# A change to a kernel

A Trainium2 kernel in Tile. Each change is traced through the code before it is run; then its result is given, and at the end why.

## The inputs

From the reference program:

~~~python
D_MODEL = 1024
BATCH = 1
SEQ = 512
DEPTH = 1
HEAD_DIM = 64
NA_HEADS = 8
NB_HEADS = 8
NB_KV_HEADS = 2
GRID_W = 64
NA_KH_MAX = 8
NA_KW = 16
WIN = 128
BLOCK = 128
ROPE_THETA = 10000.0
D_FF = 2816
EPS = 1e-6
WIDTH_A = NA_HEADS * HEAD_DIM
WIDTH_BQ = NB_HEADS * HEAD_DIM
WIDTH_BKV = NB_KV_HEADS * HEAD_DIM
D_IN = 3 * WIDTH_A + WIDTH_BQ + 2 * WIDTH_BKV + 2 * D_MODEL
SPLITS = (WIDTH_A, 2 * WIDTH_A, 3 * WIDTH_A,
          3 * WIDTH_A + WIDTH_BQ,
          3 * WIDTH_A + WIDTH_BQ + WIDTH_BKV,
          3 * WIDTH_A + WIDTH_BQ + 2 * WIDTH_BKV,
          3 * WIDTH_A + WIDTH_BQ + 2 * WIDTH_BKV + D_MODEL)
DEPTH_2 = 2
N_MIXERS = 2
CONV_K = 4
M_INNER = 2 * D_MODEL
M_HEADS = 4
M_DV = M_INNER // M_HEADS
M_DK = M_DV // 2
M_CHUNK = 64
R_WIDTH = 3 * D_MODEL // 2
R_BLOCKS = 8
R_BS = R_WIDTH // R_BLOCKS
LRU_C = 8.0
N_A = (DEPTH_2 + 1) // 2
N_B = DEPTH_2 // 2
_drawn_inputs = setup_inputs
def setup_inputs(seed=0):
    out = dict(first_inputs(seed))
    for name, value in second_inputs(seed + 1).items():
        if name != "x":
            out[name + "_2"] = value
    return out
def setup_inputs(seed=0):
    import zlib
    import numpy as np
    out = dict(_drawn_inputs(seed))
    spreads = {}
    factors = {'ffn1_norm': 3.975,
     'mix_norm': 8.0,
     'na_rpb': 5.038,
     'sink_logit': 8.0,
     'ffn2_norm': 4.755,
     'm_conv_b_2': 3.162,
     'm_b_i_2': 64.0,
     'm_skip_2': 3.59,
     'r_b_a_2': 55.734,
     'r_b_x_2': 29.102,
     'm_norm_w_2': 3.101}
    for name, (base, spread) in spreads.items():
        noise = np.random.default_rng([zlib.crc32(name.encode()), seed]).standard_normal(out[name].shape)
        drawn = base * np.exp(spread * noise) if base else spread * noise
        out[name] = __import__('jax').numpy.asarray(drawn.astype(out[name].dtype))
    for name, factor in factors.items():
        out[name] = (out[name] * factor).astype(out[name].dtype)
    return out
~~~

## The kernel

This version passes the check below. Parts that the changes do not touch are left out, as marked.

~~~python
from contextlib import ExitStack
import concourse.bass as bass
import concourse.tile as tile
from concourse import mybir
from concourse.masks import make_identity
from concourse._compat import with_exitstack
F32 = mybir.dt.float32
F32R = mybir.dt.float32r
AF = mybir.ActivationFunctionType
ALU = mybir.AluOpType
PSUM = bass.MemoryType.PSUM
P = 128
T = 512
D = 1024
KD = D // P
FF = 2816
KF = FF // P
EPS = 1e-6
NEG = -1e30
BIG = 3e38
WU = 1024
BOOST = 75
EVAC = 100
VEC = {}
_n = 0
for _name, _w in (
    ("g1", 8), ("gm", 8), ("g2", 8), ("gf", 8), ("l0", 8), ("l1", 8), ("fin", 8),
    ("mcw", 64), ("mcb", 16), ("mnw", 16), ("msk", 16),
    ("rcw", 48), ("rcb", 12), ("rba", 12), ("rbx", 12), ("lam", 12),
    ("sink", 8), ("bi", 1), ("bf", 1),
):
    VEC[_name] = (_n, _w)
    _n += _w
NVEC = _n
PAD = 478
@with_exitstack
def kernel_body(ctx: ExitStack, tc: tile.TileContext, a, out):
    nc = tc.nc
    V, S, G, PE = nc.vector, nc.scalar, nc.gpsimd, nc.tensor
    cp = ctx.enter_context(tc.tile_pool(name="cp", bufs=1))
    op = ctx.enter_context(tc.tile_pool(name="op", bufs=1))
    ap = ctx.enter_context(tc.tile_pool(name="ap", bufs=40))
    wp = ctx.enter_context(tc.tile_pool(name="wp", bufs=5))
    sp = ctx.enter_context(tc.tile_pool(name="sp", bufs=32))
    hp = ctx.enter_context(tc.tile_pool(name="hp", bufs=KD))
    rp = ctx.enter_context(tc.tile_pool(name="rp", bufs=2))
    xp = ctx.enter_context(tc.tile_pool(name="xp", bufs=18))
    vp = ctx.enter_context(tc.tile_pool(name="vp", bufs=5))
    pp = ctx.enter_context(tc.tile_pool(name="pp", bufs=4, space=PSUM))
    qp = ctx.enter_context(tc.tile_pool(name="qp", bufs=4, space=PSUM))
    def act_tile(dt=F32):
        return ap.tile([P, T], dt, tag="act", name="act")
    def bank():
        return pp.tile([P, T], F32, tag="bank", name="bank")
    def ctile(dt=F32):
        return xp.tile([P, T], dt, tag="chain", name="chain")
    def cbank():
        return qp.tile([P, T], F32, tag="cbank", name="cbank")
    def small(n):
        return sp.tile([P, 16], F32, tag="small", name="small")[:, :n]
    def f(t):
        return t.bitcast(F32)
    vec = cp.tile([P, NVEC + PAD], F32, tag="vec", name="vec")
    S.dma_start(vec[:, :NVEC], a["vec"])
    def vc(name, i=0, n=None):
        o, w = VEC[name]
        return vec[:, o + i : o + i + (1 if n is None else n)]
    ident = cp.tile([P, P], F32, tag="ident", name="ident")
    make_identity(nc, ident)
    ones = op.tile([P, T], F32, tag="ones", name="ones")
    V.memset(ones, 1.0)
    warm = cp.tile([P, 1], F32, tag="warm", name="warm")
    S.activation(warm, ones[:, :1], AF.Tanh)
    mhalf = cp.tile([P, 16], F32, tag="mhalf", name="mhalf")
    G.memset(mhalf, -0.5)
    def wload(src, cols=WU):
        with tc.high_priority(offset=BOOST):
            raw = wp.tile([P, WU], F32, tag="raw", name="raw", bufs=3)
            nc.sync.dma_start(raw[:, :cols], src)
            hi = wp.tile([P, WU], F32R, tag="hi", name="hi")
            S.copy(hi[:, :cols], raw[:, :cols])
            lo = wp.tile([P, WU], F32R, tag="lo", name="lo")
            V.tensor_tensor(lo[:, :cols], raw[:, :cols], f(hi[:, :cols]), op=ALU.subtract)
        return hi, lo
    with tc.high_priority(offset=1000):
        first = [wload(a["gu1"][0])]
    h = []
    for k in range(KD):
        t = hp.tile([P, T], F32, tag="h", name="h")
        with tc.high_priority(offset=1000):
            nc.sync.dma_start(t, a["xT"][k * P : (k + 1) * P, :])
        h.append(t)
    def mm3(ps, st, mv, start, stop):
        PE.matmul(ps, st[0], mv[0], start=start, stop=False)
        PE.matmul(ps, st[0], mv[1], start=False, stop=False)
        PE.matmul(ps, st[1], mv[0], start=False, stop=stop)
    def cut(pair, sl):
        return pair[0][:, sl], pair[1][:, sl]
    def split(x, mk=act_tile):
        hi = mk(F32R)
        S.copy(hi, x)
        lo = mk(F32R)
        V.tensor_tensor(lo, x, f(hi), op=ALU.subtract)
        return hi, lo
    def rowcol(t):
        return t.rearrange("p (r c) -> p r c", c=64)
    def colrow(t):
        return t.rearrange("p (c r) -> p r c", r=8)
    def operand(x, gain, perm=False):
        xs = []
        for k in range(KD):
            hi, lo = act_tile(F32R), act_tile(F32R)
            xi, hv, lv = (rowcol(x[k]), colrow(hi), colrow(lo)) if perm else (x[k], hi, lo)
            with tc.high_priority(offset=200):
                S.activation(hv, xi, AF.Copy, scale=gain[:, k : k + 1])
                V.scalar_tensor_tensor(lv, xi, gain[:, k : k + 1], f(hv), op0=ALU.mult, op1=ALU.subtract)
            xs.append((hi, lo))
        return xs
    def group(w, xs, ps=None, start=True, stop=True, base=0):
        if ps is None:
            ps = bank()
        n = len(xs)
        for k in range(n):
            c = (base + k) * P
            mm3(ps, cut(w, slice(c, c + P)), xs[k], start and k == 0, stop and k == n - 1)
        return ps
    def sumsq(x, perm=False, gain=None, fuse=False):
        acc = None
        for k in range(KD):
            sq = ctile()
            S.activation(sq, x[k], AF.Square, scale=1.0 if gain is None else gain[:, k : k + 1])
            if k == KD - 1:
                if fuse:
                    break
                t = ctile() if perm else sq
                v = (colrow(t), rowcol(sq), rowcol(acc)) if perm else (t, sq, acc)
                V.tensor_tensor(*v, op=ALU.add)
                sq = t
            elif k:
                V.tensor_tensor(sq, sq, acc, op=ALU.add)
            acc = sq
        ps = cbank()
        for b in range(4):
            c = slice(b * P, (b + 1) * P)
            PE.matmul(ps[:, b : b + 1], acc[:, c], ones[:, :1], start=True, stop=not fuse)
            if fuse:
                PE.matmul(ps[:, b : b + 1], sq[:, c], ones[:, :1], start=False, stop=True)
        return ps[:, :4]
    def rstd(ms):
        rs = small(4)
        V.tensor_scalar(rs, ms, 1.0 / D, EPS, op0=ALU.mult, op1=ALU.add)
        G.tensor_tensor(rs, rs, mhalf[:, :4], op=ALU.pow)
        return rs
    def rows(rs):
        ps = cbank()
        for b in range(4):
            PE.transpose(ps[:, b * P : (b + 1) * P], rs[:, b : b + 1].to_broadcast([P, P]), ident)
        rb = rp.tile([P, T], F32, tag="rb", name="rb")
        V.tensor_copy(rb, ps)
        return rb
    def stats(x, perm=False):
        rs = rstd(sumsq(x, perm))
        return rs, rows(rs)
    def silu2(ps, rb):
        g = act_tile()
        with tc.high_priority(offset=EVAC):
            V.tensor_tensor(g, ps, rb, op=ALU.mult)
        th = act_tile()
        S.activation(th, g, AF.Tanh, scale=0.5)
        s = act_tile()
        V.scalar_tensor_tensor(s, th, 1.0, g, op0=ALU.add, op1=ALU.mult)
        return s
    def ffn(x, gain, gu, dn, pre=None):
        xs = operand(x, gain)
        pre = pre or [wload(gu[0])]
        pre = [group(pre[n] if n < len(pre) else wload(gu[n]), xs, (bank if n < 2 else cbank)()) for n in range(4)]
        _, rb = stats(x)
        for k0 in range(0, KF, 8):
            k1 = min(KF, k0 + 8)
            pr = []
            for j in range(k0, k1):
                pg, pu = pre[2 * j : 2 * j + 2] if j < 2 else [group(wload(gu[2 * j + i]), xs) for i in range(2)]
                s = silu2(pg, rb)
                u = act_tile()
                with tc.high_priority(offset=EVAC):
                    V.tensor_tensor(u, pu, rb, op=ALU.mult)
                V.tensor_tensor(u, u, s, op=ALU.mult)
                pr.append(split(u))
            for o in range(KD):
                w = wload(dn[o][:, k0 * P : k1 * P], (k1 - k0) * P)
                ps = group(w, pr)
                with tc.high_priority(offset=EVAC):
                    V.scalar_tensor_tensor(x[o], ps, 0.25, x[o], op0=ALU.mult, op1=ALU.add)
    ffn(h, vc("g1", 0, 8), a["gu1"], a["dn1"], first)
    def mixer(x):
        xs = operand(x, vc("gm", 0, 8), perm=True)
        win = a["win"]
        pre = [group(wload(win[4 * (n % 2) + n // 2]), xs, (bank if n < 2 else cbank)()) for n in range(4)]
        rs, rb = stats(x, perm=True)
        def q_group(i):
            ps = pre[2 * i] if i < 2 else group(wload(win[i]), xs)
            t = act_tile()
            with tc.high_priority(offset=EVAC):
                V.scalar_tensor_tensor(t, ps, 0.125, rb, op0=ALU.mult, op1=ALU.mult)
            return t
        def k_group(i):
            ps = pre[2 * i + 1] if i < 2 else group(wload(win[4 + i]), xs)
            t = act_tile()
            with tc.high_priority(offset=EVAC):
                V.tensor_tensor(t, ps, rb, op=ALU.mult)
            return t
        def v_groups():
            vps = [bank() for _ in range(4)]
            for kk in range(4):
                w = wload(win[8 + kk])
                for b in range(4):
                    for j in range(2):
                        k = 2 * kk + j
                        mm3(vps[b], cut(xs[k], slice(b * P, b * P + P)), cut(w, slice(j * T, (j + 1) * T)),
                            k == 0, k == KD - 1)
            for b in range(4):
                t = vp.tile([P, T + 32], F32, tag="v", name="v")
                with tc.high_priority(offset=EVAC):
                    S.activation(t[:, :T], vps[b], AF.Copy, scale=rs[:, b : b + 1])
                va.append(t)
        rope_t = {}
        def rope_tables():
            for i in range(2):
                t = act_tile()
                S.dma_start(t, a["rope"][i])
                rope_t[i] = t
        def rope(ps, scale):
            t = act_tile()
            with tc.high_priority(offset=EVAC):
                V.scalar_tensor_tensor(rowcol(t), colrow(ps), scale, colrow(rb), op0=ALU.mult, op1=ALU.mult)
            r = act_tile()
            for q in range(4):
                s = q ^ 1
                nc.sync.dma_start(r[32 * q : 32 * q + 32, :], t[32 * s : 32 * s + 32, :])
            V.tensor_tensor(t, t, rope_t[0], op=ALU.mult)
            V.tensor_tensor(r, r, rope_t[1], op=ALU.mult)
            V.tensor_tensor(t, t, r, op=ALU.add)
            return t
        def kb_group():
            rope_tables()
            bk.append(rope(group(wload(win[16]), xs), 1.0))
        def qb_group(i):
            bq.append(rope(group(wload(win[12 + i]), xs), 0.125))
        def vb_group():
            ps = group(wload(win[17]), xs)
            t = act_tile()
            with tc.high_priority(offset=EVAC):
                V.tensor_tensor(rowcol(t), colrow(ps), colrow(rb), op=ALU.mult)
            pv = bank()
            for b in range(4):
                PE.transpose(pv[:, b * P : (b + 1) * P], t[:, b * P : (b + 1) * P], ident)
            vb = act_tile()
            S.copy(vb, pv)
            bv.append(vb)
        def gate(i):
            ps = group(wload(win[i]), xs)
            g = act_tile()
            with tc.high_priority(offset=EVAC):
                V.tensor_tensor(g, ps, rb, op=ALU.mult)
            S.activation(g, g, AF.Tanh, scale=0.5)
            return g
        def branch(br, o2, gts, y):
            w = wload(br[o2])
            for j in range(2):
                ps = group(w, y, base=4 * j)
                g = gts[2 * o2 + j]
                with tc.high_priority(offset=EVAC):
                    V.scalar_tensor_tensor(g, g, 1.0, ps, op0=ALU.add, op1=ALU.mult)
        def softmax(ps, n, e, bt, nm, sm, i, init):
            sx = ctile()
            V.tensor_tensor_reduce(sx[:, :n], ps, bt, scale=-1.0, scalar=init, op0=ALU.add, op1=ALU.min,
                                   accum_out=nm[:, i : i + 1])
            S.activation(e, sx[:, :n], AF.Exp, bias=nm[:, i : i + 1], scale=-1.0, accum_out=sm[:, i : i + 1])
        qc, kc, va, bk, bq, bv, ga, gb, ya, yb = ([] for _ in range(10))
        bias = {}
        def bias_tile(i):
            if i not in bias:
                bias[i] = ctile()
                S.dma_start(bias[i], a["bias"][i])
        def na_scores(i, hf):
            bias_tile(i)
            if hf:
                bias_tile(4 + i // 2)
            wid = (256, 256) if hf == 0 else (256, 128)
            pss = [cbank() for _ in range(2)]
            ros = [slice(64 * e, 64 * e + 64) for e in range(2)]
            for j in range(2):
                b = 2 * hf + j
                for e, ro in enumerate(ros):
                    pj = pss[e][:, 256 * j : 256 * j + wid[j]]
                    if b < 3:
                        PE.matmul(pj, qc[i][ro, 64 + 128 * b : 192 + 128 * b], kc[i][ro, 128 * b : 128 * b + 256],
                                  start=True, stop=True)
                    else:
                        PE.matmul(pj[0:64], qc[i][ro, 0:64], kc[i][ro, 0:128], start=True, stop=True)
                        PE.matmul(pj[64:128], qc[i][ro, 448:512], kc[i][ro, 384:512], start=True, stop=True)
            pms = []
            for e, ps in enumerate(pss):
                nm, sm, rc = small(2), small(2), small(2)
                pm = ctile()
                for j in range(2):
                    if 2 * hf + j < 3:
                        bt = bias[i][:, e * 256 : e * 256 + 256]
                    else:
                        bt = bias[4 + i // 2][:, (2 * (i % 2) + e) * 128 : (2 * (i % 2) + e) * 128 + 128]
                    c = slice(256 * j, 256 * j + wid[j])
                    softmax(ps[:, c], wid[j], pm[:, c], bt, nm, sm, j, BIG)
                V.reciprocal(rc, sm)
                for j in range(2):
                    c = slice(256 * j, 256 * j + wid[j])
                    V.tensor_scalar(pm[:, c], pm[:, c], rc[:, j : j + 1], None, op0=ALU.mult)
                pms.append(pm)
            return pms, sum(wid)
        def na_values(i, hf, po, pms, tot):
            ptcs = []
            for e, pm in enumerate(pms):
                pt = (cbank, bank)[e]()
                for c in range(0, tot, P):
                    PE.transpose(pt[:, c : c + P], pm[:, c : c + P], ident)
                ptc = ctile()
                S.copy(ptc[:, :tot], pt[:, :tot])
                ptcs.append(ptc)
            for j in range(2):
                b = 2 * hf + j
                for kb in range(2):
                    for e, ptc in enumerate(ptcs):
                        ro = slice(64 * e, 64 * e + 64)
                        hd = slice((2 * i + e) * 64, (2 * i + e) * 64 + 64)
                        if b < 3:
                            c = 256 * j + kb * P
                            PE.matmul(po[ro, 64 + 128 * b : 192 + 128 * b], va[b + kb][:, hd], ptc[:, c : c + P],
                                      start=kb == 0, stop=kb == 1)
                        elif kb == 0:
                            PE.matmul(po[ro, 0:64], va[0][:, hd], ptc[:, 256:320], start=True, stop=True)
                        else:
                            PE.matmul(po[ro, 448:512], va[3][:, hd], ptc[:, 320:384], start=True, stop=True)
        mask, nsink = [], []
        def gqa_consts():
            m = ctile()
            G.memset(m[:, :384], 0.0)
            G.affine_select(m[:, 0:128], m[:, 0:128], pattern=[[1, 128]], compare_op=ALU.is_ge, fill=NEG,
                            base=0, channel_multiplier=-1)
            G.affine_select(m[:, 256:384], m[:, 256:384], pattern=[[-1, 128]], compare_op=ALU.is_ge, fill=NEG,
                            base=0, channel_multiplier=1)
            mask.append(m)
            t = cp.tile([P, 8], F32, tag="nsink", name="nsink")
            V.tensor_scalar(t, vc("sink", 0, 8), -1.0, None, op0=ALU.mult)
            nsink.append(t)
        def gqa_scores(nb, fills):
            b0, b1 = max(0, nb - 1), min(4, nb + 2)
            n = (b1 - b0) * P
            mo = (b0 - nb + 1) * P
            ros = [slice(64 * g, 64 * g + 64) for g in range(2)]
            nms, sms = ([small(4) for _ in range(2)] for _ in range(2))
            es = ([], [])
            for i in range(4):
                pss = [cbank() for _ in range(2)]
                for ps, ro in zip(pss, ros):
                    PE.matmul(ps[:, :n], bq[i][ro, nb * P : nb * P + P], bk[0][ro, b0 * P : b1 * P],
                              start=True, stop=True)
                for g, ps in enumerate(pss):
                    e = ctile()
                    softmax(ps[:, :n], n, e[:, :n], mask[0][:, mo : mo + n], nms[g], sms[g], i,
                            nsink[0][:, 4 * g + i : 4 * g + i + 1])
# ... lines 370 to 381 left out
        def gqa_values(nb, po, es):
            b0, b1 = max(0, nb - 1), min(4, nb + 2)
            for kb in range(b0, b1):
                ptcs = []
# ... lines 386 to 396 left out
        def gqa_out(nb, po):
            if not yb:
                yb.extend((act_tile(F32R), act_tile(F32R)) for _ in range(4))
            for i in range(4):
                hv, lv = (colrow(z)[:, 2 * nb : 2 * nb + 2, :] for z in yb[i])
                pi = rowcol(po)[:, 2 * i : 2 * i + 2, :]
                S.copy(hv, pi)
                V.tensor_tensor(lv, pi, f(hv), op=ALU.subtract)
        def add_gate(lst, i):
            lst.append(gate(i))
# ... lines 407 to 418 left out
        def fills(n=1):
            for _ in range(n):
                if fill:
                    fill.pop()()
        its = [(i, hf) for i in range(4) for hf in range(2)]
# ... lines 424 to 449 left out
        mg = []
        for o in range(KD):
            V.tensor_tensor(ga[o], ga[o], gb[o], op=ALU.add)
            mg.append(split(ga[o]))
        for o in range(KD):
            ps = group(wload(a["wout"][o]), mg)
            with tc.high_priority(offset=EVAC):
                V.scalar_tensor_tensor(rowcol(x[o]), colrow(ps), 0.5, rowcol(x[o]), op0=ALU.mult, op1=ALU.add)
    mixer(h)
    ffn(h, vc("g2", 0, 8), a["gu2"], a["dn2"])
    def mlstm(x):
        g0 = small(8)
        V.tensor_tensor(g0, vc("gf", 0, 8), vc("l0", 0, 8), op=ALU.mult)
        xs = operand(x, g0)
        psf = group(wload(a["mif"]), xs, cbank())
        pre = [group(wload(a["mh"][0][j]), xs) for j in range(2)]
        s1 = sumsq(x)
        s2 = sumsq(x, gain=vc("gf", 0, 8))
        rs1 = rstd(s1)
        ms = small(4)
        V.tensor_tensor(ms, rs1, rs1, op=ALU.mult)
        V.tensor_tensor(ms, ms, s2, op=ALU.mult)
        rs = rstd(ms)
        V.tensor_tensor(rs, rs, rs1, op=ALU.mult)
        rsh = small(4)
        V.tensor_scalar(rsh, rs, 0.5, None, op0=ALU.mult)
        rb = rows(rs)
        nwh = cp.tile([P, 16], F32, tag="nwh", name="nwh")
        V.tensor_scalar(nwh, vc("mnw", 0, 16), 0.5, None, op0=ALU.mult)
        skq = cp.tile([P, 16], F32, tag="skq", name="skq")
        V.tensor_scalar(skq, vc("msk", 0, 16), 0.25, None, op0=ALU.mult)
        R = slice(0, 4)
        gT, em, cT = (cp.tile([P, 16], F32, tag=n, name=n) for n in ("gT", "em", "cT"))
        def row():
            return ctile()[R, :]
        def gate_rows():
            it, ft = row(), row()
            V.tensor_tensor(it, psf[0:4, :], rb[0:4, :], op=ALU.mult)
            V.tensor_scalar(it, it, vc("bi")[R], None, op0=ALU.add)
            V.tensor_tensor(ft, psf[32:36, :], rb[32:36, :], op=ALU.mult)
            V.tensor_scalar(ft, ft, vc("bf")[R], None, op0=ALU.add)
            ps = cbank()
            for b in range(4):
                PE.transpose(ps[:, 4 * b : 4 * b + 4], ft[:, b * P : (b + 1) * P], ident[R, R])
            fT, t = small(16), small(16)
            V.tensor_copy(fT, ps[:, :16])
            V.scalar_tensor_tensor(t, fT, -1.0, fT, op0=ALU.mult, op1=ALU.max)
            S.activation(t, t, AF.Exp, scale=-1.0)
            l = log1p(t, lambda: small(16))
            V.scalar_tensor_tensor(fT, fT, 0.0, l, op0=ALU.min, op1=ALU.subtract)
            ps = cbank()
            for b in range(4):
                PE.transpose(ps[R, b * P : (b + 1) * P], fT[:, 4 * b : 4 * b + 4], ident)
            ct, gt, cm = row(), row(), row()
            V.tensor_tensor_scan(ct, ones[R, :], ps[R, :], 0.0, op0=ALU.mult, op1=ALU.add)
            V.tensor_tensor(gt, it, ct, op=ALU.subtract)
            V.tensor_tensor_scan(cm, ones[R, :], gt, 0.0, op0=ALU.mult, op1=ALU.max)
            V.tensor_tensor(ct, ct, cm, op=ALU.add)
            ps = cbank()
            for i, t in enumerate((gt, ct, cm)):
                for b in range(4):
                    c = 16 * i + 4 * b
                    PE.transpose(ps[:, c : c + 4], t[:, b * P : (b + 1) * P], ident[R, R])
            V.tensor_copy(gT, ps[:, 0:16])
            S.activation(em, ps[:, 16:32], AF.Exp, scale=-1.0)
            V.tensor_copy(cT, ps[:, 32:48])
        def residual():
            rb1 = rows(rs1)
            for k in range(KD):
                V.scalar_tensor_tensor(x[k], x[k], vc("gf", k), rb1, op0=ALU.mult, op1=ALU.mult)
        st = [dict() for _ in range(4)]
        def z_proj(hd):
            st[hd]["z2"] = [silu2(group(wload(a["mh"][hd][4 + j]), xs), rb) for j in range(4)]
        def x_proj(hd):
            xm, xr = [], []
            for j in range(4):
                ps = pre.pop(0) if pre else group(wload(a["mh"][hd][j]), xs)
                t = act_tile()
                with tc.high_priority(offset=EVAC):
                    V.tensor_tensor(t, ps, rb, op=ALU.mult)
                xm.append(split(t))
                xr.append(t)
            st[hd].update(xm=xm, xr=xr)
        def x_conv(hd):
            xc2, xcs = [], []
            for j, t in enumerate(st[hd].pop("xr")):
                c = conv(t, "mcw", 16, "mcb", 4 * hd + j)
                th = act_tile()
                S.activation(th, c, AF.Tanh, scale=0.5)
                V.scalar_tensor_tensor(c, th, 1.0, c, op0=ALU.add, op1=ALU.mult)
                xc2.append(c)
                xcs.append(split(c))
            st[hd].update(xc2=xc2, xcs=xcs)
        def v_proj(hd):
            xm = st[hd].pop("xm")
            vps = [bank() for _ in range(4)]
            for kk in range(2):
                w = wload(a["mh"][hd][14 + kk])
                for b in range(4):
                    for j in range(2):
                        k = 2 * kk + j
                        mm3(vps[b], cut(xm[k], slice(b * P, b * P + P)), cut(w, slice(j * T, (j + 1) * T)),
                            k == 0, k == 3)
            vt = []
            for b in range(4):
                hi = vp.tile([P, T + 32], F32R, tag="v", name="v")
                lo = act_tile(F32R)
                with tc.high_priority(offset=EVAC):
                    S.copy(hi[:, :T], vps[b])
                    V.tensor_tensor(lo, vps[b], f(hi[:, :T]), op=ALU.subtract)
                G.memset(hi[:, T : T + 2].bitcast(F32), 1.0)
                vt.append((hi, lo))
            st[hd]["v"] = vt
        def qk_proj(hd):
            xcs = st[hd].pop("xcs")
            qk = []
            for i in range(2):
                w = wload(a["mh"][hd][12 + i])
                w3 = tuple(z.rearrange("p (k m) -> p k m", k=4) for z in w)
                for m in range(2):
                    ps = bank()
                    for k in range(4):
                        mm3(ps, tuple(z[:, k, m * P : (m + 1) * P] for z in w3), xcs[k], k == 0, k == 3)
                    t = act_tile()
                    with tc.high_priority(offset=EVAC):
                        S.activation(t, ps, AF.Copy, scale=(1.0 / 32, 0.5)[i])
                    qk.append(t)
            st[hd]["qk"] = qk
        def o_proj(hd):
            ops = [bank() for _ in range(4)]
            for kk in range(4):
                w = wload(a["mh"][hd][8 + kk])
                for b in range(4):
                    for j in range(2):
                        k = 2 * kk + j
                        mm3(ops[b], cut(xs[k], slice(b * P, b * P + P)), cut(w, slice(j * T, (j + 1) * T)),
                            k == 0, k == KD - 1)
            ot = []
            for b in range(4):
                t = ctile()
                with tc.high_priority(offset=EVAC):
                    S.activation(t, ops[b], AF.Tanh, scale=rsh[:, b : b + 1])
                ot.append(t)
            st[hd]["o"] = ot
        def scores(hd):
            qk = st[hd].pop("qk")
            ps = cbank()
            for b in range(4):
                c = 4 * b + hd
                PE.transpose(ps[:, b * P : (b + 1) * P], cT[:, c : c + 1].to_broadcast([P, P]), ident)
            cb = ctile()
            V.tensor_copy(cb, ps)
            sm = []
            for s in range(4):
                n = T - s * P
                ps = cbank()
                for k in range(2):
                    PE.matmul(ps[:, :n], qk[2 + k][:, s * P : s * P + P], qk[k][:, s * P :], start=k == 0, stop=k == 1)
                e = ctile()
                V.tensor_scalar(e[:, :n], cb[:, s * P :], gT[:, 4 * s + hd : 4 * s + hd + 1], 0.0,
                                op0=ALU.subtract, op1=ALU.max)
                S.activation(e[:, :n], e[:, :n], AF.Exp, scale=-1.0)
                G.affine_select(e[:, :P], e[:, :P], pattern=[[1, P]], compare_op=ALU.is_ge, fill=0.0,
                                base=0, channel_multiplier=-1)
                V.tensor_tensor(e[:, :n], ps[:, :n], e[:, :n], op=ALU.mult)
                hi, lo = act_tile(F32R), act_tile(F32R)
                S.copy(hi[:, :n], e[:, :n])
                V.tensor_tensor(lo[:, :n], e[:, :n], f(hi[:, :n]), op=ALU.subtract)
                sm.append((hi, lo))
            st[hd]["sm"] = sm
        def numer(hd):
            sm, vt, qp = st[hd].pop("sm"), st[hd].pop("v"), st[hd]["o"]
            s1, s2, dn, ss = small(4), small(4), small(4), small(4)
            for b in range(4):
                pa, pb = cbank(), cbank()
                for s in range(b + 1):
                    wh, wl = cut(sm[s], slice((b - s) * P, (b - s) * P + P))
                    vh, vl = vt[s]
                    for ps, c0, c1, n in ((pa, 0, 256, 256), (pb, 256, 514, 258)):
                        PE.matmul(ps[:, :n], wh, vh[:, c0:c1], start=s == 0, stop=False)
                        PE.matmul(ps[:, :256], wh, vl[:, c0 : c0 + 256], start=False, stop=False)
                        PE.matmul(ps[:, :n], wl, vh[:, c0:c1], start=False, stop=s == b)
                V.tensor_copy(dn[:, b : b + 1], pb[:, 256:257])
                t = qp[b]
                V.scalar_tensor_tensor(t[:, :256], t[:, :256], 1.0, pa[:, :256], op0=ALU.add, op1=ALU.mult,
                                       accum_out=s1[:, b : b + 1])
                V.scalar_tensor_tensor(t[:, 256:], t[:, 256:], 1.0, pb[:, :256], op0=ALU.add, op1=ALU.mult,
                                       accum_out=s2[:, b : b + 1])
            V.tensor_tensor(s1, s1, s2, op=ALU.add)
            V.tensor_scalar(s1, s1, -1.0 / T, None, op0=ALU.mult)
            for b in range(4):
                t = ctile()
                S.activation(t, qp[b], AF.Square, bias=s1[:, b : b + 1], accum_out=ss[:, b : b + 1])
            w_ = small(4)
            V.scalar_tensor_tensor(dn, dn, -1.0, dn, op0=ALU.mult, op1=ALU.max)
            V.tensor_tensor(dn, dn, em.rearrange("p (b h) -> p h b", h=4)[:, hd, :], op=ALU.max)
            V.reciprocal(w_, dn)
            V.tensor_scalar(w_, w_, 0.5, None, op0=ALU.mult)
            V.tensor_tensor(ss, ss, w_, op=ALU.mult)
# ... lines 649 to 652 left out
            for b in range(4):
                V.tensor_scalar(qp[b], qp[b], s1[:, b : b + 1], w_[:, b : b + 1], op0=ALU.add, op1=ALU.mult)
        def y_out(hd):
            qp, xc2, z2 = st[hd].pop("o"), st[hd].pop("xc2"), st[hd].pop("z2")
            ys = []
            for j in range(4):
                ps = cbank()
                for b in range(4):
                    PE.transpose(ps[:, b * P : (b + 1) * P], qp[b][:, j * P : (j + 1) * P], ident)
                i = 4 * hd + j
                S.activation(xc2[j], xc2[j], AF.Copy, scale=skq[:, i : i + 1])
                V.scalar_tensor_tensor(xc2[j], ps, nwh[:, i : i + 1], xc2[j], op0=ALU.mult, op1=ALU.add)
                V.tensor_tensor(xc2[j], xc2[j], z2[j], op=ALU.mult)
                ys.append(split(xc2[j], ctile))
            st[hd]["y"] = ys
        def out_proj(hd, o0=0, o1=4):
            ys = st[hd]["y"]
            for o2 in range(o0, o1):
                w = wload(a["mo"][hd][o2])
                for j in range(2):
                    ps = group(w, ys, base=4 * j)
                    o = 2 * o2 + j
                    with tc.high_priority(offset=EVAC):
                        V.tensor_tensor(x[o], ps, x[o], op=ALU.add)
        x_proj(0)
# ... lines 678 to 683 left out
        for hd in range(3):
            scores(hd)
            (o_proj if hd else v_proj)(hd)
            numer(hd)
            z_proj(hd + 1)
# ... lines 689 to 706 left out
        V.tensor_scalar(z, y, 2.0, None, op0=ALU.add)
        V.reciprocal(z, z)
        V.tensor_tensor(z, z, y, op=ALU.mult)
        z2 = mk()
        V.tensor_tensor(z2, z, z, op=ALU.mult)
# ... lines 712 to 715 left out
        V.scalar_tensor_tensor(p, p, 1.0, z, op0=ALU.add, op1=ALU.mult)
        V.tensor_scalar(p, p, 2.0, None, op0=ALU.mult)
        return p
    def conv(t, w, nt, b, i):
        c = act_tile()
        V.tensor_scalar(c, t, vc(w, 3 * nt + i), vc(b, i), op0=ALU.mult, op1=ALU.add)
        for j in range(2, -1, -1):
            s = 3 - j
            V.scalar_tensor_tensor(c[:, s:], t[:, : T - s], vc(w, j * nt + i), c[:, s:], op0=ALU.mult, op1=ALU.add)
        return c
    mlstm(h)
    def rglru(x):
        xs = operand(x, vc("l1", 0, 8))
        pre = [group(wload(a["rxr"][j]), xs, (bank if j < 2 else cbank)()) for j in range(3)]
        _, rb = stats(x)
# ... lines 731 to 736 left out
        S.activation(t, t, AF.Exp, scale=-1.0)
# ... lines 738 to 740 left out
        V.tensor_tensor(spl, spl, l, op=ALU.add)
        sp4, sp2 = small(12), small(12)
        V.tensor_scalar(sp4, spl, -4.0, None, op0=ALU.mult)
        V.tensor_scalar(sp2, spl, 2.0, None, op0=ALU.mult)
        blocks = ((0, 0), (1, 0), (0, 1), (1, 1), (2, 1), (1, 2), (2, 2))
        st = [dict() for _ in range(4)]
        def x_proj(p):
            xc, xcs = [], []
            for j in range(3):
                i = 3 * p + j
                ps = pre.pop(0) if pre else group(wload(a["rxr"][i]), xs)
                t = act_tile()
                with tc.high_priority(offset=EVAC):
                    V.tensor_tensor(t, ps, rb, op=ALU.mult)
                c = conv(t, "rcw", 12, "rcb", i)
                xc.append(c)
                xcs.append(split(c))
            st[p].update(xc=xc, xcs=xcs)
        def g_proj(p):
            st[p]["z2"] = [silu2(group(wload(a["rg"][3 * p + j]), xs), rb) for j in range(3)]
# ... lines 761 to 777 left out
        def recur(p):
# ... lines 779 to 797 left out
            return ys
        def out_proj(hf, ys, o0=0, o1=KD):
            for o in range(o0, o1):
                ps = group(wload(a["ro"][hf][o], 6 * P), ys)
                with tc.high_priority(offset=EVAC):
                    V.scalar_tensor_tensor(x[o], ps, 0.25, x[o], op0=ALU.mult, op1=ALU.add)
# ... lines 804 to 845 left out
def layouts(inputs):
    import numpy as np
    i = {k: np.asarray(v) for k, v in inputs.items()}
    def kt(w):
        k, m = w.shape
        return np.ascontiguousarray(w.reshape(k // P, P, m).transpose(1, 0, 2)).reshape(P, -1)
    def cols(w):
        return [kt(w[:, c : c + P]) for c in range(0, w.shape[1], P)]
    def kpairs(w):
        return [kt(w[k : k + 2 * P]) for k in range(0, w.shape[0], 2 * P)]
# ... lines 856 to 862 left out
    a["win"] = np.stack(
        cols(w[:, 0:512]) + cols(w[:, 512:1024]) + kpairs(w[:, 1024:1536])
        + cols(w[:, 1536:2048][:, perm]) + cols(w[:, 2048:2304]) + cols(w[:, 2304:]))
    def two(w):
        c = cols(w)
        return np.stack([np.concatenate(c[j : j + 2], axis=1) for j in range(0, 8, 2)])
# ... lines 869 to 879 left out
    b1 = b.reshape(4, 2, P, 256).transpose(0, 2, 1, 3).reshape(4, P, 512)
# ... lines 881 to 883 left out
    b2 = e.reshape(2, 4, P, P).transpose(0, 2, 1, 3).reshape(2, P, 512)
# ... lines 885 to 917 left out
    def pv(v):
        return v.reshape(-1, P).T
    def head4(v):
        o = np.zeros((P, 1), np.float32)
        o[:4, 0] = v
        return o
    parts = {
# ... lines 925 to 930 left out
        "lam": pv(i["r_lam_2"][0]), "sink": np.tile(i["sink_logit"][0][None, :], (P, 1)),
# ... lines 932 to 935 left out
def kernel(**inputs):
# ... lines 937 to 942 left out
    args = {
        k: nc.dram_tensor(f"in_{k}_dram", v.shape, mybir.dt.from_np(v.dtype), kind="ExternalInput").ap()
        for k, v in lay.items()
    }
    out = nc.dram_tensor("out_0_dram", (T, D), F32, kind="ExternalOutput").ap()
# ... lines 948 to 950 left out
    got = r.results[0]["out_0_dram"]
    return got[None]
~~~

## The check

Each version is built for the chip and then run in the instruction-level simulator with its race detector on. The run must end, and the outputs must be finite and agree with the reference within bounds. A version can fail by a data race, a semaphore race, a deadlock, NaN or inf, wrong values, a read of memory that it has not written, or a refusal by the build. The simulator fills memory that was never written with NaN and refuses most reads of bytes that still belong to an earlier tile. Tile gives a tile its slot at its first write; tiles of one tag take their slots in the order in which the code first writes them, while other ready work may be reordered; a deadlock over slots is found when the kernel is built.

## Change 1, to the kernel above

~~~diff
--- before.py
+++ after.py
@@ -39,9 +39,10 @@
     V, S, G, PE = nc.vector, nc.scalar, nc.gpsimd, nc.tensor
     cp = ctx.enter_context(tc.tile_pool(name="cp", bufs=1))
     op = ctx.enter_context(tc.tile_pool(name="op", bufs=1))
-    ap = ctx.enter_context(tc.tile_pool(name="ap", bufs=40))
+    ap = ctx.enter_context(tc.tile_pool(name="ap", bufs=34))
     wp = ctx.enter_context(tc.tile_pool(name="wp", bufs=5))
     sp = ctx.enter_context(tc.tile_pool(name="sp", bufs=32))
+    gp = ctx.enter_context(tc.tile_pool(name="gp", bufs=2))
     hp = ctx.enter_context(tc.tile_pool(name="hp", bufs=KD))
     rp = ctx.enter_context(tc.tile_pool(name="rp", bufs=2))
     xp = ctx.enter_context(tc.tile_pool(name="xp", bufs=18))
@@ -75,7 +76,7 @@
     G.memset(mhalf, -0.5)
     def wload(src, cols=WU):
         with tc.high_priority(offset=BOOST):
-            raw = wp.tile([P, WU], F32, tag="raw", name="raw", bufs=3)
+            raw = wp.tile([P, WU], F32, tag="raw", name="raw", bufs=4)
             nc.sync.dma_start(raw[:, :cols], src)
             hi = wp.tile([P, WU], F32R, tag="hi", name="hi")
             S.copy(hi[:, :cols], raw[:, :cols])
@@ -170,27 +171,181 @@
         s = act_tile()
         V.scalar_tensor_tensor(s, th, 1.0, g, op0=ALU.add, op1=ALU.mult)
         return s
+    def raw_load(parts, adds):
+        raw = wp.tile([P, WU], F32, tag="raw", name="raw", bufs=4)
+        c = 0
+        for src in parts:
+            n = src.shape[-1]
+            nc.sync.dma_start(raw[:, c : c + n], src)
+            c += n
+        if adds is not None:
+            G.dma_start(raw.rearrange("p (r c) -> p r c", r=2), adds.unsqueeze(1).to_broadcast([P, 2, T]),
+                        accum_op=ALU.add)
+        return raw
+    def wsplit(raw):
+        hi = wp.tile([P, WU], F32R, tag="hi", name="hi")
+        S.copy(hi, raw)
+        lo = wp.tile([P, WU], F32R, tag="lo", name="lo")
+        V.tensor_tensor(lo, raw, f(hi), op=ALU.subtract)
+        return hi, lo
+    class Pair:
+        def __init__(self, top, low):
+            self.top, self.low, self.w = top, low, {}
+        def load(self):
+            top, low = self.top, self.low
+            with tc.high_priority(offset=BOOST):
+                self.r2 = raw_load([low[:, T:], top[:, :T]], low[:, :T])
+                self.r1 = raw_load([top], None)
+        def halves(self, raw, one, two):
+            hl = wsplit(raw)
+            self.w[one], self.w[two] = cut(hl, slice(0, T)), cut(hl, slice(T, WU))
+        def first(self):
+            with tc.high_priority(offset=BOOST):
+                self.halves(self.r1, "a11", "a12")
+                self.halves(self.r2, "s1", "s3")
+        def sums(self):
+            r1, r2 = self.r1, self.r2
+            with tc.high_priority(offset=BOOST):
+                V.tensor_tensor(r2[:, :T], r2[:, :T], r1[:, :T], op=ALU.add)
+                V.tensor_tensor(r2[:, T:], r2[:, :T], r1[:, T:], op=ALU.add)
+                self.halves(r2, "s2", "s4")
+        def last(self):
+            with tc.high_priority(offset=BOOST):
+                t = vp.tile([P, T + 32], F32, tag="v", name="v")
+                nc.sync.dma_start(t[:, :T], self.low[:, T:])
+                hi = vp.tile([P, T + 32], F32R, tag="v", name="v")
+                S.copy(hi[:, :T], t[:, :T])
+                lo = vp.tile([P, T + 32], F32R, tag="v", name="v")
+                V.tensor_tensor(lo[:, :T], t[:, :T], f(hi[:, :T]), op=ALU.subtract)
+            self.w["a22"] = cut((hi, lo), slice(0, T))
+    HT = T // 2
+    L, R = slice(0, HT), slice(HT, T)
+    def xhalves(x, gain, rb):
+        b = {n: [] for n in ("b11", "b21", "b22", "t1", "t2", "t3", "t4")}
+        def step(k):
+            xn = []
+            for i in (k, k + 4):
+                t = act_tile()
+                V.scalar_tensor_tensor(t, x[i], gain[:, i : i + 1], rb, op0=ALU.mult, op1=ALU.mult)
+                xn.append(t)
+            one, two = xn
+            b1 = act_tile(F32R)
+            S.copy(b1[:, L], one[:, L])
+            V.tensor_tensor(b1[:, R], one[:, L], f(b1[:, L]), op=ALU.subtract)
+            b["b11"].append((b1[:, L], b1[:, R]))
+            b2 = split(two)
+            b["b21"].append(cut(b2, L))
+            b["b22"].append(cut(b2, R))
+            t12, t34 = ctile(), ctile()
+            V.tensor_tensor(t12[:, L], one[:, L], one[:, R], op=ALU.subtract)
+            V.scalar_tensor_tensor(t12[:, R], t12[:, L], -1.0, two[:, R], op0=ALU.mult, op1=ALU.subtract)
+            V.tensor_tensor(t34[:, L], two[:, R], one[:, R], op=ALU.subtract)
+            V.scalar_tensor_tensor(t34[:, R], t12[:, R], -1.0, two[:, L], op0=ALU.mult, op1=ALU.subtract)
+            for t, n in ((t12, ("t1", "t2")), (t34, ("t3", "t4"))):
+                pr = split(t, ctile)
+                b[n[0]].append(cut(pr, L))
+                b[n[1]].append(cut(pr, R))
+        return b, step
+    def product(ps, w, xk):
+        for k in range(4):
+            mm3(ps, cut(w, slice(k * P, k * P + P)), xk[k], k == 0, k == 3)
+    def quarters(t):
+        return t.rearrange("p (r c) -> p r c", c=HT)
+    def twice(t):
+        return t.unsqueeze(1).to_broadcast([P, 2, HT])
+    def pair_products(pair, b, nxt, between):
+        w = pair.w
+        if nxt:
+            nxt.load()
+        m = bank()
+        product(m[:, L], w["a11"], b["b11"])
+        p1 = ctile()
+        with tc.high_priority(offset=EVAC):
+            S.copy(p1[:, L], m[:, L])
+        c1, c2 = cbank(), cbank()
+        product(c1[:, L], w["a12"], b["b21"])
+        if nxt:
+            nxt.first()
+        between(0)
+        product(c2[:, L], w["s1"], b["t1"])
+        product(c2[:, R], w["s3"], b["t3"])
+        product(c1[:, R], w["s2"], b["t2"])
+        t = gp.tile([P, 2 * T], F32, tag="four", name="four")
+        v = act_tile()
+        with tc.high_priority(offset=EVAC):
+            V.tensor_tensor(quarters(t)[:, 0:4:3], quarters(c1), twice(p1[:, L]), op=ALU.add)
+            V.tensor_tensor(quarters(v), quarters(c2), twice(t[:, 3 * HT :]), op=ALU.add)
+            V.scalar_tensor_tensor(t[:, 3 * HT :], c2[:, R], 1.0, v[:, L], op0=ALU.mult, op1=ALU.add)
+        between(1)
+        c3 = bank()
+        product(c3[:, L], w["s4"], b["b22"])
+        if nxt:
+            nxt.sums()
+        product(c3[:, R], w["a22"], b["t4"])
+        if nxt:
+            nxt.last()
+        with tc.high_priority(offset=EVAC):
+            V.tensor_tensor(t[:, HT : 3 * HT], c3, v, op=ALU.add)
+        g, u = t[:, :T], t[:, T:]
+        th = act_tile()
+        S.activation(th, g, AF.Tanh, scale=0.5)
+        V.scalar_tensor_tensor(g, th, 1.0, g, op0=ALU.add, op1=ALU.mult)
+        V.scalar_tensor_tensor(u, u, -1.0, g, op0=ALU.mult, op1=ALU.mult)
+        return split(u)
     def ffn(x, gain, gu, dn, pre=None):
         xs = operand(x, gain)
         pre = pre or [wload(gu[0])]
         pre = [group(pre[n] if n < len(pre) else wload(gu[n]), xs, (bank if n < 2 else cbank)()) for n in range(4)]
         _, rb = stats(x)
-        for k0 in range(0, KF, 8):
-            k1 = min(KF, k0 + 8)
-            pr = []
-            for j in range(k0, k1):
-                pg, pu = pre[2 * j : 2 * j + 2] if j < 2 else [group(wload(gu[2 * j + i]), xs) for i in range(2)]
-                s = silu2(pg, rb)
-                u = act_tile()
-                with tc.high_priority(offset=EVAC):
-                    V.tensor_tensor(u, pu, rb, op=ALU.mult)
-                V.tensor_tensor(u, u, s, op=ALU.mult)
-                pr.append(split(u))
-            for o in range(KD):
-                w = wload(dn[o][:, k0 * P : k1 * P], (k1 - k0) * P)
-                ps = group(w, pr)
-                with tc.high_priority(offset=EVAC):
-                    V.scalar_tensor_tensor(x[o], ps, 0.25, x[o], op0=ALU.mult, op1=ALU.add)
+        def plain(j):
+            pg, pu = pre[2 * j : 2 * j + 2] if j < 2 else [group(wload(gu[2 * j + i]), xs) for i in range(2)]
+            s = silu2(pg, rb)
+            u = act_tile()
+            with tc.high_priority(offset=EVAC):
+                V.tensor_tensor(u, pu, rb, op=ALU.mult)
+            V.tensor_tensor(u, u, s, op=ALU.mult)
+            return split(u)
+        def down(o, w, base, us):
+            ps = group(w, us, base=base)
+            with tc.high_priority(offset=EVAC):
+                V.scalar_tensor_tensor(x[o], ps, 0.25, x[o], op0=ALU.mult, op1=ALU.add)
+        def down_two(o, k0):
+            c = slice(k0 * P, k0 * P + T)
+            with tc.high_priority(offset=BOOST):
+                raw = raw_load([dn[o][:, c], dn[o + 1][:, c]], None)
+                return wsplit(raw)
+        b, step = xhalves(x, gain, rb)
+        pr = [plain(0), plain(1)]
+        for k in range(4):
+            step(k)
+        pr += [plain(2), plain(3)]
+        def down_job(j):
+            if j >= 20:
+                return lambda i: None
+            o, got, us = 2 * (j % 4), [], old
+            def step(i):
+                if i < 0:
+                    got.append(down_two(o, 4 * (j // 4 - 1)))
+                else:
+                    down(o + i, got[0], 4 * i, us)
+            return step
+        cur = Pair(gu[8], gu[9])
+        cur.load()
+        cur.first()
+        cur.sums()
+        cur.last()
+        old, new = pr, []
+        for j in range(4, KF):
+            nxt = Pair(gu[2 * j + 2], gu[2 * j + 3]) if j + 1 < KF else None
+            job = down_job(j)
+            job(-1)
+            new.append(pair_products(cur, b, nxt, job))
+            cur = nxt
+            if j % 4 == 3 and j < 19:
+                old, new = new, []
+        for o in range(KD):
+            dw = wload(dn[o][:, 16 * P :], 6 * P)
+            down(o, dw, 0, new)
     ffn(h, vc("g1", 0, 8), a["gu1"], a["dn1"], first)
     def mixer(x):
         xs = operand(x, vc("gm", 0, 8), perm=True)
@@ -225,8 +380,9 @@
                 va.append(t)
         rope_t = {}
         def rope_tables():
+            both = gp.tile([P, 2 * T], F32, tag="four", name="four")
             for i in range(2):
-                t = act_tile()
+                t = both[:, i * T : (i + 1) * T]
                 S.dma_start(t, a["rope"][i])
                 rope_t[i] = t
         def rope(ps, scale):
@@ -257,9 +413,15 @@
             vb = act_tile()
             S.copy(vb, pv)
             bv.append(vb)
+        room = []
         def gate(i):
             ps = group(wload(win[i]), xs)
-            g = act_tile()
+            if i < 20:
+                if not room:
+                    room.append(gp.tile([P, 2 * T], F32, tag="four", name="four"))
+                g = room[0][:, (i - 18) * T : (i - 17) * T]
+            else:
+                g = act_tile()
             with tc.high_priority(offset=EVAC):
                 V.tensor_tensor(g, ps, rb, op=ALU.mult)
             S.activation(g, g, AF.Tanh, scale=0.5)
~~~

### Trace

1. Hunks in order.
- Pools: `ap` 40 to 34 slots of 2048 B; new `gp`, 2 slots of tag "four", 4096 B each; `raw` 3 to 4 slots of 4096 B.
- New helpers: `raw_load` (with an accumulating DMA on G), `wsplit`, `Pair`, `xhalves`, `product`, `pair_products`. They use tags raw, hi, lo, v, act, chain, four and PSUM tags bank and cbank.
- `ffn`: plain products for j 0..3, seven half-size products for j 4..21, with down projections interleaved.
- `mixer`: the rope tables and gates 18 and 19 move from "act" to "four".

2. Space. Bytes per partition removed: 6*2048 = 12288. Added: 4096 (raw) + 8192 (four) = 12288. The net is zero, so the total of the passing kernel stands.

3. Does the seven-product algebra hold? Name the gate halves A1, A2 (first and second K half), the up halves U1, U2, and x as B11, B12 (first K half, left and right tokens), B21, B22. `raw_load([low[:, T:], top[:, :T]], low[:, :T])` gives r2 = [U2+U1, A1+U1] = s1, s3. `sums` gives s2 = U1+U2+A1 and s4 = s2+A2. The code's t1 = B11-B12, t2 = -t1-B22, t3 = B22-B12, t4 = -t2-B21.
With the up rows negated these are Winograd's factors: both signs flip in s1*t1 and s2*t2, and a22*t4 is -P4. Then t quarter 0 = P1+P2 = C11, and quarter 3 = P1+P6 = U2. v = [U2+P5, U2+P7]. Quarter 3 then becomes P7+U2+P5 = C22, and the middle is c3+v = [C12, C21]. The up half comes out negated, and `scalar_tensor_tensor(u, u, -1.0, g...)` restores it.

4. Are the down indices right? j=4: o=0, k0=0, `old`=pr, the plain products 0..3. j=7: o=6, then swap. j=16..19: k0=12, with outputs 12..15. j=19 does not swap (`j < 19`), so `new` ends with 16..21, six pairs, against `dn[o][:, 16 * P :]`, 768 columns = 6P. `us = old` is bound when `down_job` runs, before the swap. Every block is used once.

5. New operands. The accumulating DMA is issued from G, where the Trainium skill allows accumulation; its source repeats but each destination element is named once. The plain DMAs into raw come first, and Tile orders the accumulate behind them. PSUM inputs: c1 with p1, c2 with t, c2 with v, c3 with v: one PSUM tensor each. `[:, 0:4:3]` names quarters 0 and 3. All four quarters of t are written before `g, u` are read.

6. Can a `start=True` in one bank spoil another group? c1[:, L] is traced in full before c1[:, R]; c2 and c3 likewise. The skill states that `first_mm` clears bits and not data, so a finished half survives. The left half's operands are also traced first: a12 comes from the earlier split in `first`, and b21 precedes t2 in each `step`.

7. Slots hi/lo (5). In pair j: three of the current pair, one for `down_two`, then `nxt.first` wants two. The fifth is free, and the sixth waits for a11/a12, whose last reader is `product(c1[:, L], ...)`, which needs none of the new ones. `sums` comes after s1/s3 are read by c2. Tag v: hi, lo of the old a22 plus three is 5. raw: the down tile is transient, and r1, r2 are two of four. four: t dies at `split(u)`.

8. Chain (18). `xhalves` keeps 4 per step. At step 3: 12 kept + t12, t34 + 4 = 18, exact. Afterwards 16 stay and p1 takes one of two.

9. act (34) in `ffn`. xs holds 16. After plain 0 and 1: 4 more. At step 3: 9 of b plus one, two, b1, hi, lo = 5, total 34, exact. After that 32 stay. plain(2): g is 33, th is 34, s asks for a 35th. Does it deadlock? xs is freed by plain(3)'s matmuls, which need weights and two banks: plain(2) holds at most two of the four and plain(3) takes two others. They need no act tile, so they can run first and free 16. In the pair loop: 12 + 8 + 8 + v + th = 30, and step ends fit.

10. Mixer. Six slots fewer, four uses moved to "four". `both` and `room` take its two slots, ffn1's being dead. gate(18) and gate(19) write distinct halves before `S.activation` reads them. The fill order and parts of the attention code are left out, so its peak cannot be formed.

11. mlstm with 34. `y_out(0)` pops z2, and the loop makes only z2 of 1..3, so z_proj(0) stands outside it, presumably in left-out lines 678 to 683. `v_proj(0)` follows `scores(0)`, so xm stays through `x_conv(0)`. Holding everything would be xs 16 + xm 8 + z2 4 + (c, hi, lo)*4 = 40, the old size exactly. With 34, is there a way out? qk_proj's four groups fit four banks, and their k=0 matmuls need only xcs[0]; once all four have read it, two slots return, then xcs[1] likewise. That needs matmuls to run as they become ready, and the banks not to be held by an earlier product waiting for an act tile. If z_proj stood between x_conv and qk_proj, its outputs could hold the banks and close a cycle. The order is not printed.

12. `numer(0)`: xs 16 + xc2 4 + z2 4 + sm 8 + v lo 4 = 36 against 34. lo[2] and lo[3] wait. Blocks b=0 and b=1 finish with v[0], v[1]; b=2 and b=3 then hold the four cbanks, and their s=0 and s=1 matmuls release sm[0], sm[1], lo[0], lo[1]. So again a ready order exists, by letting b=3's early matmuls precede b=2's s=2. For later heads with v made first, sm[3] waits only on qk and then on b=3, s=0, which program order already gives.

13. rglru has 16 for xs and 9 per x_proj plus gate tiles; `recur` is left out, so no total is formed.

14. Weighing. Algebra, indices, operand rules and the new tags close. The riskiest change is `bufs=34`, sharpest in mlstm, where progress relies on matmuls reordered ahead; the printed release points (qk_proj's k loop, numer's s loop) give a way through. The printed lines show no closed cycle, and a pass is forecast, with a slot deadlock at build as the main alternative.

Verdict before the run: it passes the check (chance of passing: 66 in 100).

### Result

The version deadlocked.

~~~text
DeadlockException: Deadlock detected!
Tile act_10816 (needed by I-10817, InstActivation from kernel.py::737) is waiting for a slot of tag 'act' (without tag= or offset=, a tile's tag is its name) of pool 'ap' (bufs=34); all of that tag's slots are held by act_10062, act_10063, act_10066, act_10067, act_10070, act_10071, act_10074, act_10075, act_10078, act_10079, act_10082, act_10083, act_10086, act_10087, act_10090, act_10091, act_10271, act_10273, act_10277, act_10279, act_10314, act_10316, act_10351, act_10353, act_10390, act_10427, act_10464, act_10501, act_10566, act_10578, act_10590, act_10602, act_10780, act_10795.
Tile hi_11193 (needed by I-11194, InstTensorCopy from kernel.py::82) is waiting for a slot of tag 'hi' (without tag= or offset=, a tile's tag is its name) of pool 'wp' (bufs=5); all of that tag's slots are held by hi_10894, hi_10924, hi_11082, hi_11119, hi_11156.
Tile bank_10890 (needed by I-10910, InstMatmult from kernel.py::95) is waiting for a slot of tag 'bank' (without tag= or offset=, a tile's tag is its name) of pool 'pp' (bufs=4); all of that tag's slots are held by bank_10803, bank_10818, bank_10888, bank_10889.
Tile raw_11387 (needed by I-11388, InstDMACopy from kernel.py::80) is waiting for a slot of tag 'raw' (without tag= or offset=, a tile's tag is its name) of pool 'wp' (bufs=4); all of that tag's slots are held by raw_11191, raw_11276, raw_11313, raw_11350.
If the tiles on a line above must be live at the same time, raise bufs= for their tag or give some of them another tag.
  line 1110, in kernel: with tile.TileContext(nc) as tc:
~~~

## Trying a fix

`act` has 34 slots. The ids fit `mlstm` head 0: 16 `xs`, 8 `xm` (10271 to 10353), 4 `z2` (10390 to 10501), 4 `xc2` (10566 to 10602), and two results of `qk_proj`, 10780 and 10795. The third, act_10816, finds no slot, so banks 10803 and 10818 stay full. `v_proj` holds 10888 and 10889 and waits for bank_10890; it cannot release `xm`. The `hi` and `raw` lines follow. These values need 16 + 8 + 4 + 4 + 4 = 36; `bufs=34` set it off. Two more slots are needed, but the change balances space exactly. The two `four` slots are dead by `mlstm` and hold four `z2` tiles. `g_proj` in `rglru` likely meets the same squeeze; two of its three tiles move too.

~~~diff
--- before.py
+++ after.py
@@ -163,5 +163,8 @@
         rs = rstd(sumsq(x, perm))
         return rs, rows(rs)
-    def silu2(ps, rb):
+    def four_halves(n):
+        ts = [gp.tile([P, 2 * T], F32, tag="four", name="four") for _ in range(n)]
+        return [t[:, i * T : (i + 1) * T] for t in ts for i in range(2)]
+    def silu2(ps, rb, s=None):
         g = act_tile()
         with tc.high_priority(offset=EVAC):
@@ -169,5 +172,6 @@
         th = act_tile()
         S.activation(th, g, AF.Tanh, scale=0.5)
-        s = act_tile()
+        if s is None:
+            s = act_tile()
         V.scalar_tensor_tensor(s, th, 1.0, g, op0=ALU.add, op1=ALU.mult)
         return s
@@ -682,5 +686,6 @@
         st = [dict() for _ in range(4)]
         def z_proj(hd):
-            st[hd]["z2"] = [silu2(group(wload(a["mh"][hd][4 + j]), xs), rb) for j in range(4)]
+            zs = four_halves(2)
+            st[hd]["z2"] = [silu2(group(wload(a["mh"][hd][4 + j]), xs), rb, zs[j]) for j in range(4)]
         def x_proj(hd):
             xm, xr = [], []
@@ -920,5 +925,6 @@
             st[p].update(xc=xc, xcs=xcs)
         def g_proj(p):
-            st[p]["z2"] = [silu2(group(wload(a["rg"][3 * p + j]), xs), rb) for j in range(3)]
+            zs = four_halves(1) + [None]
+            st[p]["z2"] = [silu2(group(wload(a["rg"][3 * p + j]), xs), rb, zs[j]) for j in range(3)]
         def gates(p):
             xcs = st[p].pop("xcs")
~~~

Head 0 now needs 16 + 8 + 4 + 4 = 32 `act` slots through `qk_proj`, so its banks drain and `v_proj` can release `xm`. SBUF stays the same. The next head's `z2` must wait for `y_out` of the head before, which printed lines show taking no `act` tile or `bank`. `x_conv` still wants 36 at once, but it already got through with less room. The main risk is the left-out order in later heads and `recur`. Chance of passing: 66 in 100.

The patched version passed the check.

The run confirms that the build no longer deadlocks and the check passes; the patched version was not run on a chip. The patch cures the fault for the check and keeps every part of the change. It gives up overlap: both "four" slots serve one head, so the next head's `z2` waits for the earlier tiles to be released. The `rglru` hunk guessed at left-out `recur` and was not tested alone, so its need is unproven.

## Why change 1 failed

A tile waits until a slot of its tag is free; the message states this rule. The count of 36 closes a cycle because `v_proj(0)`, the last reader of `xm`, needs four banks together, while two banks cannot be emptied without `act` slots. Nothing else helps: `scores(0)` itself needs all of q/k. Before the change, 40 slots held the 36, so the banks emptied and `v_proj` could run. The calls before the loop are left out; that the `z2` tiles of head 0 were made before its `xc2` tiles is read from the ids in the message.

On a chip. The build stops while the instructions are being ordered, so no program exists and nothing reaches a chip.

The trace in hindsight. Step 11 went wrong. It reached the right function and doubted `bufs=34`, but rested its way out on this: the four groups fit four banks and "two slots return, then xcs[1] likewise". That release did happen, yet it was assumed to be enough. `t = act_tile()` in `qk_proj` was never counted among the tiles live after `xcs` is gone.

Step 11 also tied the danger to a product holding banks before q/k. The holders were the q/k sums themselves, against the later `v_proj`, which the printed loop places after `scores(0)`.

Step 12's count for `numer(0)` was not what stopped the build. In the patched version its four `z2` tiles have left the tag, so 32 remain of the 36. Step 14 ranked the slot deadlock second, where the missing count and the four banks that `v_proj(0)` needs together decide the case.

To carry over. When a tag loses slots, count at each stage the tiles still held plus the stage's own outputs, after its inputs are released. If that exceeds the slots, check whether every step that could free one needs something, here PSUM banks, that is held until the waiting outputs are written.
